# A change to a kernel

A Trainium2 kernel in Tile. Each change is traced through the code before it is run; then its result is given, and at the end why.

## The inputs

From the reference program:

~~~python
D_MODEL = 1024
BATCH = 1
SEQ = 256
DEPTH = 1
EPS = 1e-6
A_GROUPS = 8
A_GROUP_DIM = D_MODEL // A_GROUPS
A_WIDTH = A_GROUPS * A_GROUP_DIM
CHUNK = 128
B_HEADS = 8
B_HEAD_DIM = D_MODEL // 16
B_V_DIM = 2 * B_HEAD_DIM
QK_WIDTH = B_HEADS * 2 * B_HEAD_DIM
B_WIDTH = B_HEADS * B_V_DIM
Q_BLOCK = 128
IN_COLS = 2 * A_WIDTH + 2 * QK_WIDTH + B_WIDTH
N_GROUPS = 4
EXPERTS_PER_GROUP = 8
N_EXPERTS = N_GROUPS * EXPERTS_PER_GROUP
TOP_K = 2
D_EXPERT = D_MODEL // 4
MOE_BLOCK = 128
kernel_name = "hybrid_gmlp_diffattn_hiermoe"
_drawn_inputs = setup_inputs
def setup_inputs(seed: int = 0) -> dict:
    key = jax.random.key(seed)
    ks = jax.random.split(key, 32)
    f32 = jnp.float32
    L, D = DEPTH, D_MODEL
    def nrm(k, shape, scale):
        return jax.random.normal(k, shape, f32) * scale
    def gain(k, shape):
        return 1.0 + 0.02 * jax.random.normal(k, shape, f32)
    return {
        "x": jax.random.normal(ks[0], (BATCH, SEQ, D), f32),
        "norm1_g": gain(ks[1], (L, D)),
        "w_in": nrm(ks[2], (L, D, IN_COLS), D ** -0.5),
        "v_norm_g": gain(ks[3], (L, A_GROUPS, A_GROUP_DIM)),
        "w_s": nrm(ks[4], (L, A_GROUPS, CHUNK, CHUNK), CHUNK ** -0.5),
        "b_s": 1.0 + 0.02 * jax.random.normal(ks[5], (L, A_GROUPS, CHUNK), f32),
        "q_norm_g": gain(ks[6], (L, B_HEAD_DIM)),
        "k_norm_g": gain(ks[7], (L, B_HEAD_DIM)),
        "lambda_q1": nrm(ks[8], (L, B_HEAD_DIM), 0.1),
        "lambda_k1": nrm(ks[9], (L, B_HEAD_DIM), 0.1),
        "lambda_q2": nrm(ks[10], (L, B_HEAD_DIM), 0.1),
        "lambda_k2": nrm(ks[11], (L, B_HEAD_DIM), 0.1),
        "sub_norm_g": gain(ks[12], (L, B_V_DIM)),
        "w_up_a": nrm(ks[13], (L, A_WIDTH, D), A_WIDTH ** -0.5),
        "w_up_b": nrm(ks[14], (L, B_WIDTH, D), B_WIDTH ** -0.5),
        "w_gate": nrm(ks[15], (L, D, 2 * D), D ** -0.5),
        "b_gate": nrm(ks[16], (L, 2 * D), 0.02),
        "w_out": nrm(ks[17], (L, D, D), D ** -0.5),
        "norm2_g": gain(ks[18], (L, D)),
        "w_rg": nrm(ks[19], (L, D, N_GROUPS), D ** -0.5),
        "b_rg": nrm(ks[20], (L, N_GROUPS), 0.01),
        "w_re": nrm(ks[21], (L, D, N_EXPERTS), D ** -0.5),
        "b_re": nrm(ks[22], (L, N_EXPERTS), 0.01),
        "w1": nrm(ks[23], (L, N_EXPERTS, D, D_EXPERT), D ** -0.5),
        "w3": nrm(ks[24], (L, N_EXPERTS, D, D_EXPERT), D ** -0.5),
        "w2": nrm(ks[25], (L, N_EXPERTS, D_EXPERT, D), D_EXPERT ** -0.5),
    }
def setup_inputs(seed=0):
    import zlib
    import numpy as np
    out = dict(_drawn_inputs(seed))
    spreads = {}
    factors = {'v_norm_g': 19.824,
     'b_s': 13.983,
     'q_norm_g': 4.844,
     'k_norm_g': 3.324,
     'lambda_k1': 8.0,
     'lambda_q2': 8.0,
     'sub_norm_g': 17.611,
     'b_gate': 3.571,
     'b_rg': 36.36,
     'b_re': 25.065,
     'norm2_g': 4.641}
    for name, (base, spread) in spreads.items():
        noise = np.random.default_rng([zlib.crc32(name.encode()), seed]).standard_normal(out[name].shape)
        drawn = base * np.exp(spread * noise) if base else spread * noise
        out[name] = __import__('jax').numpy.asarray(drawn.astype(out[name].dtype))
    for name, factor in factors.items():
        out[name] = (out[name] * factor).astype(out[name].dtype)
    return out
~~~

## The kernel

This version passes the check below.

~~~python
import concourse.bass as bass
import concourse.tile as tile
from concourse import mybir
from concourse.masks import make_identity
F32 = mybir.dt.float32
F32R = mybir.dt.float32r
BF16 = mybir.dt.bfloat16
I32 = mybir.dt.int32
U32 = mybir.dt.uint32
AF = mybir.ActivationFunctionType
ALU = mybir.AluOpType
AX = mybir.AxisListType
PSUM = bass.MemoryType.PSUM
P = 128
D = 1024
T = 256
NT = 2
KC = 8
EPS = 1e-6
LAM_INIT = 0.2
NEG = -1.0e30
NWARM = 38
GLO, GPART = (12, 44), 320
LAG = (0, 1, 2, 2, 2, 4, 5, 6, 6, 7, 9)
LAG_QK = (1, 1, 3, 5)
LAG_V = (1, 2, 3, 5, 6)
HEAD0, HS = 2, 3
LAG_U = (1, 2, 2)
NCH0, NCH1, NPOS = 2, 6, (5, 6, 7)
PARK = (5, 7)
AT = (10, 3)
NFIRST, XN_AT = 4, 3
NSLOT = 20
RESERVE = (6, 3, 2, 0, 0, 0, 0, 0, 1)
SL = 32
NW = (20, 10)
LASTW = (128, 128)
QUARTERS = (0, 2, 1, 3)
NGRP = 8
NCH = 12
ROUNDS = T // SL
PV_G1, PV_G2, PV_GV, PV_BG, PV_GQ, PV_GK, PV_GS, PV_N = 0, 8, 16, 24, 40, 41, 42, 43
class Slots:
    def __init__(self, pool, tag, n):
        self.free = []
        self.owner = {}
        self.k = 0
        self.add(pool, tag, n)
    def add(self, pool, tag, n):
        self.free += [(pool, f"{tag}{i}") for i in range(n)]
    def take(self, shape, dtype, name):
        s = self.free.pop(0)
        self.k += 1
        t = s[0].tile(shape, dtype, tag=s[1], name=f"{name}_{self.k}")
        self.owner[id(t)] = (s, t)
        return t
    def drop(self, t):
        s, _ = self.owner.pop(id(t))
        self.free.append(s)
    def give(self, other):
        other.free += self.free
        self.free = []
class Stream:
    def __init__(self, nc, slots, srcs):
        self.nc, self.slots, self.srcs = nc, slots, srcs
        self.ready = []
        self.i = 0
    def pump(self, reserve):
        while self.i < len(self.srcs) and len(self.slots.free) > reserve:
            t = self.slots.take([P, 2048], F32, "w")
            c = 0
            for w in LASTW if self.i == len(self.srcs) - 1 else (256,):
                self.nc.sync.dma_start(t[:, c * 8:(c + w) * 8], self.srcs[self.i][:, c * 8:(c + w) * 8])
                c += w
            self.ready.append(t)
            self.i += 1
    def claim(self):
        t = self.slots.take([P, 2048], F32, "w")
        self.ready.append(t)
        self.i += 1
        return t
    def next(self):
        return self.ready.pop(0)
def trunk(tc, xT_d, xn_d, wf_d, wm_d, wst_d, bs_d, pv_d, rb_d, wr_d, out_d):
    with (
        tc.tile_pool(name="const", bufs=1) as cp,
        tc.tile_pool(name="tmp", bufs=2) as tp,
        tc.tile_pool(name="slots", bufs=1) as sp,
        tc.tile_pool(name="mm", bufs=4, space=PSUM) as mmp,
        tc.tile_pool(name="aux", bufs=4, space=PSUM) as axp,
    ):
        body(tc, cp, sp, tp, mmp, axp, xT_d, xn_d, wf_d, wm_d, wst_d, bs_d, pv_d, rb_d, wr_d, out_d)
def body(tc, cp, sp, tp, mmp, axp, xT_d, xn_d, wf_d, wm_d, wst_d, bs_d, pv_d, rb_d, wr_d, out_d):
    nc = tc.nc
    V, S, G, TE = nc.vector, nc.scalar, nc.gpsimd, nc.tensor
    slots = Slots(sp, "s", NSLOT - 3)
    hl_slots = Slots(sp, "h", 3)
    def mm_ps(name):
        return mmp.tile([P, 512], F32, tag="mm", name=name)
    def ax_ps(name):
        return axp.tile([P, 512], F32, tag="ax", name=name)
    guards = {}
    def open_pool(name, side):
        guards[name] = tc.tile_pool(name=name, bufs=1, side=side, reuse_waits="tile")
        return guards[name].__enter__()
    def close_pool(name):
        guards.pop(name).__exit__(None, None, None)
    fp = open_pool("front", "right")
    qp = open_pool("qk", "left")
    def t1k(shape, name, dt=F32):
        return tp.tile(shape, dt, tag="t1k", name=name, bufs=6)
    def t2k(shape, name):
        return fp.tile(shape, F32, tag="t2k", name=name, bufs=5)
    order = tc.manual_schedule()
    order.__enter__()
    stream = Stream(nc, slots, [wf_d[i] for i in range(40)] + [wm_d[g, c] for g in range(NGRP) for c in range(NCH)])
    pv = cp.tile([P, PV_N], F32, name="pv")
    nc.scalar.dma_start(pv, pv_d)
    xT = slots.take([P, KC, T], F32, "xT")
    xh = slots.take([P, KC, T], F32R, "xh")
    xl = slots.take([P, KC, T], F32R, "xl")
    first = [stream.claim() for _ in range(NFIRST)]
    for i in range(KC):
        nc.sync.dma_start(xT[:, i], xT_d[:, i])
        c = slice(i % 4 * 512, i % 4 * 512 + 512)
        nc.sync.dma_start(first[i // 4][:, c], wf_d[i // 4][:, c])
    xn = slots.take([P, NT, D], F32, "xn")
    for i in range(2, NFIRST):
        if i == XN_AT:
            nc.sync.dma_start(xn, xn_d)
        for c in (slice(0, 1024), slice(1024, 2048)):
            nc.sync.dma_start(first[i][:, c], wf_d[i][:, c])
    wsb = slots.take([P, 2, KC, P], F32, "wsb")
    junk = slots.take([P, 2, D], F32, "junk")
    ones_b = cp.tile([P, P], BF16, name="ones_b")
    V.memset(ones_b, 1.0)
    warm_a = cp.tile([P, 1], F32, name="warm_a")
    V.memset(warm_a, 0.0)
    S.copy(warm_a, warm_a)
    def warm(n):
        wps = ax_ps("wps")
        for _ in range(n):
            TE.matmul(wps[:, :P], ones_b, ones_b, start=True, stop=True)
    warm(NWARM)
    ident = cp.tile([P, P], F32, name="ident")
    make_identity(nc, ident)
    mhalf = cp.tile([P, 16], F32, name="mhalf")
    G.memset(mhalf, -0.5)
    dist = qp.tile([P, 3 * P], F32, name="dist")
    for sl_, base in ((slice(0, P), 0), (slice(P, 3 * P), -P)):
        n = sl_.stop - sl_.start
        G.iota(dist[:, sl_], pattern=[[1, n]], base=base, channel_multiplier=-1, allow_small_or_imprecise_dtypes=True)
        G.affine_select(dist[:, sl_], dist[:, sl_], pattern=[[-1, n]], compare_op=ALU.is_ge, fill=NEG, base=-base, channel_multiplier=1)
    utri = cp.tile([P, P], BF16, name="utri")
    io32 = cp.tile([P, 32], F32, name="io32")
    io32p = cp.tile([P, SL], F32, name="io32p")
    ior = cp.tile([P, ROUNDS - 1], F32, name="ior")
    def load_consts():
        A["lam"] = t1k([P, 256], "lam")
        nc.sync.dma_start(A["lam"], rb_d[0:256].partition_broadcast(P))
    def load_mix():
        nc.sync.dma_start(wsb[:, 0], wst_d)
        nc.sync.dma_start(wsb[:, 1], bs_d.partition_broadcast(P))
    def late_consts():
        G.affine_select(wsb[:, 0], wsb[:, 0], pattern=[[0, KC], [1, P]], compare_op=ALU.is_ge, fill=0.0, base=0, channel_multiplier=-1)
        G.memset(utri, 1.0)
        G.affine_select(utri, utri, pattern=[[1, P]], compare_op=ALU.is_gt, fill=0.0, base=0, channel_multiplier=-1)
        G.iota(io32, pattern=[[1, 32]], base=0, channel_multiplier=0, allow_small_or_imprecise_dtypes=True)
        G.iota(io32p, pattern=[[1, SL]], base=1, channel_multiplier=0, allow_small_or_imprecise_dtypes=True)
        G.iota(ior, pattern=[[SL, ROUNDS - 1]], base=SL, channel_multiplier=0, allow_small_or_imprecise_dtypes=True)
    def rsqrt_g(out, in_, n):
        G.tensor_tensor(out, in_, mhalf[:, :n], ALU.pow)
    ms = cp.tile([P, NT], F32, name="ms")
    r1 = cp.tile([P, NT], F32, name="r1")
    em = cp.tile([P, NT], F32, name="em")
    rbc = fp.tile([P, T], F32, name="rbc")
    nlam = cp.tile([P, 1], F32, name="nlam")
    gqk = cp.tile([P, 1], F32, name="gqk")
    gs = cp.tile([P, 1], F32, name="gs")
    def x_rms():
        for t in range(NT):
            S.activation(junk[:, t], xn[:, t], AF.Square, accum_out=ms[:, t:t + 1])
        V.tensor_scalar(ms, ms, 1.0 / D, EPS, ALU.mult, ALU.add)
        V.tensor_scalar_mul(em, ms, EPS)
        slots.drop(xn)
        slots.drop(junk)
    def x_r1():
        rsqrt_g(r1, ms, NT)
    dgs = []
    def x_diag():
        ones = t1k([P, P], "ones")
        G.memset(ones, 1.0)
        dgs.append(ones)
        for t in range(NT):
            dg = t1k([P, P], f"dg{t}")
            V.tensor_scalar_mul(dg, ident, r1[:, t:t + 1])
            dgs.append(dg)
    def x_rbc():
        rps = ax_ps("rps")
        for t in range(NT):
            TE.matmul(rps[:, t * P:(t + 1) * P], dgs[0], dgs[1 + t], start=True, stop=True)
        V.tensor_copy(rbc, rps[:, :T])
    def gains():
        V.tensor_scalar(gqk, pv[:, PV_GQ:PV_GQ + 1], pv[:, PV_GK:PV_GK + 1], 0.125, ALU.mult, ALU.mult)
        V.tensor_scalar_mul(gs, pv[:, PV_GS:PV_GS + 1], 1.0 - LAM_INIT)
    def small():
        lv = cp.tile([P, 2], F32, name="lv")
        le = cp.tile([P, 2], F32, name="le")
        lj = t1k([P, 64], "lj")
        for i in range(2):
            V.tensor_tensor(lj, A["lam"][:, i * 128:i * 128 + 64], A["lam"][:, i * 128 + 64:i * 128 + 128], ALU.mult)
            V.tensor_reduce(lv[:, i:i + 1], lj, AX.X, ALU.add)
        S.activation(le, lv, AF.Exp)
        V.tensor_scalar(nlam, le[:, 1:2], le[:, 0:1], LAM_INIT, ALU.subtract, ALU.subtract)
    def x_split(kc):
        g = pv[:, PV_G1 + kc:PV_G1 + kc + 1]
        S.activation(xh[:, kc], xT[:, kc], AF.Copy, scale=g)
        V.scalar_tensor_tensor(xl[:, kc], xT[:, kc], g, xh[:, kc].bitcast(F32), ALU.mult, ALU.subtract)
    A = {}
    units = []
    queued = {}
    reserve = [0]
    now = [0]
    def at(k, f):
        queued.setdefault(now[0] + k, []).append(f)
    class Unit:
        def __init__(self, half, mm, pre=None, done=None, res=None):
            self.half, self.mm, self.pre, self.done, self.res = half, mm, pre, done, res
            self.hl = None
    raws = {}
    def drop_hl(t):
        (hl_slots if id(t) in hl_slots.owner else slots).drop(t)
    def split(i, before=None):
        u = units[i]
        if u.half == 0:
            raws["w"] = stream.next()
        raw = raws["w"][:, u.half * 1024:(u.half + 1) * 1024]
        hl = (hl_slots if hl_slots.free else slots).take([P, 2, 1024], F32R, "hl")
        for j, c in enumerate((slice(0, 512), slice(512, 1024)) if i < 2 * NFIRST else (slice(0, 1024),)):
            if before:
                before(j)
            S.copy(hl[:, 0, c], raw[:, c])
            m = c.stop - (GPART if GLO[0] <= i < GLO[1] else 0)
            V.tensor_tensor(hl[:, 1, c.start:m], raw[:, c.start:m], hl[:, 0, c.start:m].bitcast(F32), ALU.subtract)
            if m < c.stop:
                G.tensor_tensor(hl[:, 1, m:c.stop], raw[:, m:c.stop], hl[:, 0, m:c.stop].bitcast(F32), ALU.subtract)
        u.hl = hl
        if u.half == 1:
            slots.drop(raws["w"])
    def mm3_nat(pss, ab, hl, j, kc, ts, first, last):
        wh = hl[:, 0, j * 512:(j + 1) * 512]
        wl = hl[:, 1, j * 512:(j + 1) * 512]
        xs = [[a[kc // 2][:, kc % 2, t * P:(t + 1) * P] if isinstance(a, list) else a[:, kc, t * P:(t + 1) * P] for a in ab] for t in ts]
        for ps, x in zip(pss, xs):
            TE.matmul(ps, x[0], wh, start=first, stop=False)
        for ps, x in zip(pss, xs):
            TE.matmul(ps, x[1], wh, start=False, stop=False)
        for ps, x in zip(pss, xs):
            TE.matmul(ps, x[0], wl, start=False, stop=last)
    def add_nat(ab, name, done, res, pre=None):
        box = {}
        for q in range(4):
            def mm(hl, q=q):
                if q == 0:
                    box["ps"] = [mm_ps(f"{name}{t}") for t in range(NT)]
                for j in range(2):
                    kc = q * 2 + j
                    mm3_nat(box["ps"], ab(), hl, j, kc, range(NT), kc == 0, kc == KC - 1)
            units.append(Unit(q % 2, mm, pre if q == 0 else None, (lambda: done(box["ps"])) if q == 3 else None, res))
    def add_T(ab, name, done, res, pre=None):
        box = {}
        for cc in range(2):
            def mm(hl, cc=cc):
                if cc == 0:
                    box["ps"] = mm_ps(name)
                o = box["ps"][:, cc * T:(cc + 1) * T]
                ah, al = ab()
                for kc in range(KC):
                    wh, wl = hl[:, 0, kc * P:(kc + 1) * P], hl[:, 1, kc * P:(kc + 1) * P]
                    TE.matmul(o, wh, ah[:, kc], start=kc == 0, stop=False)
                    TE.matmul(o, wh, al[:, kc], start=False, stop=False)
                    TE.matmul(o, wl, ah[:, kc], start=False, stop=kc == KC - 1)
            units.append(Unit(cc, mm, pre if cc == 0 else None,
                              (lambda: done(box["ps"].rearrange("p (c t) -> p c t", c=2))) if cc == 1 else None, res))
    def norm_a(pss, name):
        sqs = []
        for t in range(len(pss)):
            sq = t2k([P, 512], f"sq_{name}{t}")
            S.activation(sq, pss[t], AF.Square)
            sqs.append(sq)
        return sqs
    def norm_r(sqs, n, d, scaled, name):
        m = len(sqs)
        ss = tp.tile([P, 2, 8], F32, tag="ss", name=f"ss_{name}")
        f = tp.tile([P, 2, 8], F32, tag="f", name=f"f_{name}")
        for t in range(m):
            V.tensor_reduce(ss[:, t, :n], sqs[t].rearrange("p (n d) -> p n d", n=n), AX.X, ALU.add)
        for t in range(m):
            G.tensor_scalar(ss[:, t, :n], ss[:, t, :n], 1.0 / d, em[:, t:t + 1] if scaled else EPS, ALU.mult, ALU.add)
            rsqrt_g(f[:, t, :n], ss[:, t, :n], n)
        return f
    def norm_b(pss, n, f, name):
        qs = []
        for t in range(len(pss)):
            qn = t2k([P, 512], f"qn_{name}{t}")
            V.tensor_tensor(qn.rearrange("p (n d) -> p n d", n=n), pss[t].rearrange("p (n d) -> p n d", n=n),
                            f[:, t, :n, None].to_broadcast([P, n, 512 // n]), ALU.mult)
            qs.append(qn)
        return qs
    def transpose4(src, name):
        pt = ax_ps(name)
        for i in range(4):
            TE.transpose(pt[:, i * P:(i + 1) * P], src[:, i * P:(i + 1) * P], ident)
        return pt.rearrange("p (n d) -> p n d", n=4)
    def qk_done(pss, which, nb):
        name = f"{which}{nb}"
        st = {}
        def a():
            st["s"] = norm_a(pss, name)
        def r():
            st["f"] = norm_r(st["s"], 8, 64, True, name)
        def b():
            st["q"] = norm_b(pss, 8, st["f"], name)
        def c():
            for t in range(NT):
                pt = transpose4(st["q"][t], f"pt_{name}{t}")
                d = A[which][:, nb * 4:nb * 4 + 4, t * P:(t + 1) * P]
                if which == "q":
                    S.activation(d, pt, AF.Copy, scale=gqk)
                else:
                    S.copy(d, pt)
        for k, f in zip(LAG_QK, (a, r, b, c)):
            at(k, f)
    KL = 3 * P
    TS = (slice(0, P), slice(P, KL))
    def attn_head(h, off):
        st = {}
        def s0():
            sc = st["sc"] = qp.tile([P, 2, KL], F32, tag="t3k", name=f"sc{h}", bufs=2)
            pss = [ax_ps(f"sc{h}{c}") for c in range(2)]
            for t in range(NT):
                for c in range(2):
                    cs = slice(c * 64, c * 64 + 64)
                    TE.matmul(pss[c][:, TS[t]], A["q"][cs, h, t * P:(t + 1) * P], A["k"][cs, h, :(t + 1) * P], start=True, stop=True)
            for c in range(2):
                V.scalar_tensor_tensor(sc[:, c], dist, float(2.0 ** -(h + 1)), pss[c][:, :KL], ALU.mult, ALU.add)
            nm = st["nm"] = tp.tile([P, NT, 2], F32, tag="nm", name=f"nm{h}", bufs=3)
            for t in range(NT):
                V.tensor_reduce(nm[:, t], sc[:, :, TS[t]], AX.X, ALU.max, negate=True)
        def s1():
            sc, nm = st["sc"], st["nm"]
            sm = st["sm"] = tp.tile([P, NT, 2], F32, tag="sm", name=f"sm{h}", bufs=3)
            for t in range(NT):
                for c in range(2):
                    S.activation(sc[:, c, TS[t]], sc[:, c, TS[t]], AF.Exp, bias=nm[:, t, c:c + 1], accum_out=sm[:, t, c:c + 1])
        def s2():
            sc, nm, sm = st["sc"], st["nm"], st["sm"]
            V.reciprocal(sm, sm)
            V.tensor_scalar_mul(nm[:, :, 1], sm[:, :, 1], nlam)
        def s2b():
            sc, nm = st["sc"], st["nm"]
            for t in range(NT):
                S.activation(sc[:, 1, TS[t]], sc[:, 1, TS[t]], AF.Copy, scale=nm[:, t, 1:2])
        def s2c():
            sc, sm = st["sc"], st["sm"]
            for t in range(NT):
                V.scalar_tensor_tensor(sc[:, 0, TS[t]], sc[:, 0, TS[t]], sm[:, t, 0:1], sc[:, 1, TS[t]], ALU.mult, ALU.add)
        def s3():
            sc = st["sc"]
            pa = ax_ps(f"pa{h}")
            for c in range(3):
                TE.transpose(pa[:, c * P:(c + 1) * P], sc[:, 0, c * P:(c + 1) * P], ident)
            aT = st["aT"] = t2k([P, KL], f"aT{h}")
            S.copy(aT, pa[:, :KL])
        def s4():
            aT = st["aT"]
            if h % 2 == 0:
                A["o"] = ax_ps(f"o{h}")
            o_ps = A["o"]
            for t in range(NT):
                o = o_ps[:, ((h % 2) * 2 + t) * P:((h % 2) * 2 + t + 1) * P]
                for c in range(t + 1):
                    TE.matmul(o, aT[:, (t + c) * P:(t + c + 1) * P], A["vb"][:, c, h * P:(h + 1) * P], start=c == 0, stop=c == t)
            if h % 2 == 1:
                st["o"] = o_ps
        def s5():
            st["s"] = norm_a([st["o"]], f"o{h}")
        def s5b():
            st["f"] = norm_r(st["s"], 4, 128, False, f"o{h}")
        def s6():
            st["on"] = norm_b([st["o"]], 4, st["f"], f"o{h}")[0]
        def s7():
            hp = h // 2
            pt = transpose4(st["on"], f"pt_o{h}")
            yh = A["yb"][0][:, hp * 2:hp * 2 + 2].rearrange("p h (t q) -> p (h t) q", t=NT)
            yl = A["yb"][1][:, hp * 2:hp * 2 + 2].rearrange("p h (t q) -> p (h t) q", t=NT)
            S.activation(yh, pt, AF.Copy, scale=gs)
            V.scalar_tensor_tensor(yl, pt, gs, yh.bitcast(F32), ALU.mult, ALU.subtract)
        stages = [s0, s1, s2, s2b, s2c, s3, s4, s5, s5b, s6, s7]
        for k, f in list(zip(LAG, stages))[:11 if h % 2 == 1 else 7]:
            at(off + k, f)
    def vb_done(pss, nb):
        def a():
            for t in range(NT):
                S.activation(A["vb"][:, t, nb * 512:(nb + 1) * 512], pss[t], AF.Copy, scale=r1[:, t:t + 1])
        at(1, a)
        for i in range(4):
            attn_head(nb * 4 + i, HEAD0 + i * HS)
    def v_done(pss, nb):
        st = {}
        def a():
            st["s"] = norm_a(pss, f"v{nb}")
        def r():
            st["f"] = norm_r(st["s"], 4, 128, True, f"v{nb}")
        def b():
            st["v"] = norm_b(pss, 4, st["f"], f"v{nb}")
        def c(t):
            zp = ax_ps(f"z{nb}{t}")
            zz = t2k([P, 4, P], f"zz{nb}{t}")
            for i in range(4):
                TE.matmul(zp[:, i * P:(i + 1) * P], st["v"][t][:, i * P:(i + 1) * P], wsb[:, 0, nb * 4 + i], start=True, stop=True)
            for i in range(4):
                g = nb * 4 + i
                V.scalar_tensor_tensor(zz[:, i], zp[:, i * P:(i + 1) * P], pv[:, PV_GV + g:PV_GV + g + 1], wsb[:, 1, g], ALU.mult, ALU.add)
            G.tensor_tensor(A["zr"][:, nb * 4:nb * 4 + 4, t * P:(t + 1) * P], zz,
                            rbc[:, None, t * P:(t + 1) * P].to_broadcast([P, 4, P]), ALU.mult)
            if nb == 1 and t == 1:
                slots.drop(wsb)
        for k, f in zip(LAG_V, (a, r, b, lambda: c(0), lambda: c(1))):
            at(k, f)
    def u_done(ps, i):
        sl = slice(2 * i, 2 * i + 2)
        y = t2k([P, 2, T], f"y{i}")
        def a():
            V.tensor_tensor(y, ps, A["zr"][:, sl], ALU.mult)
        def s():
            S.copy(A["ya"][0][:, sl], y)
        def b():
            V.tensor_tensor(A["ya"][1][:, sl], y, A["ya"][0][:, sl].bitcast(F32), ALU.subtract)
            if i == 3:
                slots.drop(A["zr"])
        for k, f in zip(LAG_U, (a, s, b)):
            at(k, f)
    def g_done(ps, m, i):
        y = t2k([P, 2, T], f"yg{m}{i}")
        def a():
            V.tensor_tensor(y, ps, rbc[:, None, :].to_broadcast([P, 2, T]), ALU.mult)
        def s():
            for j in range(2):
                c = m * 8 + 2 * i + j
                S.activation(A["g"][m][i][:, j], y[:, j], AF.Sigmoid, bias=pv[:, PV_BG + c:PV_BG + c + 1])
        at(1, a)
        at(2, s)
        if m == 1 and i == 3:
            slots.drop(xh)
            slots.drop(xl)
    def a_done(ps, i):
        def a():
            d = A["g"][0][i]
            V.tensor_tensor(d, d, ps, ALU.mult)
        at(1, a)
        if i == 3:
            slots.drop(A["ya"][0])
            slots.drop(A["ya"][1])
    def b_done(ps, i):
        y = [t1k([P, T], f"ym{i}{j}") for j in range(2)]
        def a():
            for j in range(2):
                V.tensor_tensor(y[j], A["g"][1][i][:, j], ps[:, j], ALU.mult)
            for j in range(2):
                V.tensor_tensor(y[j], y[j], A["g"][0][i][:, j], ALU.add)
            for m in range(2):
                A["mg"][m][i] = A["gm"].tile([P, 2, T], F32R, tag=f"p{m}{i}", name=f"mg{m}{i}")
        def s():
            for j in range(2):
                S.copy(A["mg"][0][i][:, j], y[j])
        def b():
            for j in range(2):
                V.tensor_tensor(A["mg"][1][i][:, j], y[j], A["mg"][0][i][:, j].bitcast(F32), ALU.subtract)
        for k, f in zip(LAG_U, (a, s, b)):
            at(k, f)
        if i == 3:
            for x in A["yb"]:
                slots.drop(x)
    def pre_q():
        A["q"] = qp.tile([P, 8, T], F32, name="qT")
        A["k"] = qp.tile([P, 8, T], F32, name="kT")
    def pre_vb():
        A["vb"] = slots.take([P, NT, D], F32, "vb")
        A["yb"] = [slots.take([P, 8, T], F32R, "ybh"), slots.take([P, 8, T], F32R, "ybl")]
    def pre_v():
        A["zr"] = slots.take([P, 8, T], F32, "zr")
    def pre_u():
        A["ya"] = [slots.take([P, 8, T], F32R, "yah"), slots.take([P, 8, T], F32R, "yal")]
    def pre_ga():
        at(2, swap)
    def swap():
        slots.drop(A["vb"])
        close_pool("qk")
        slots.add(open_pool("extra", "left"), "x", 1)
        xs = slots.take([P, NT, D], F32, "xs")
        nc.sync.dma_start(xs, xn_d)
        def park(half):
            for t in range(NT):
                A["park"][t][half] = ax_ps(f"park{t}{half}")
                S.copy(A["park"][t][half], xs[:, t, half * 512:half * 512 + 512])
            if half == 1:
                slots.drop(xs)
        A["park"] = [[None] * 2 for _ in range(NT)]
        for half in range(2):
            at(PARK[half], lambda half=half: park(half))
        gm = A["gm"] = open_pool("gates", "left")
        A["g"] = [[gm.tile([P, 2, T], F32, tag=f"p{m}{i}", name=f"g{m}{i}") for i in range(4)] for m in range(2)]
        A["mg"] = [[None] * 4 for _ in range(2)]
    X = lambda: (xh, xl)
    YA = lambda: A["ya"]
    YB = lambda: A["yb"]
    MG = lambda: A["mg"]
    for nb in range(2):
        add_nat(X, f"q{nb}", lambda ps, nb=nb: qk_done(ps, "q", nb), RESERVE[0], pre_q if nb == 0 else None)
        add_nat(X, f"k{nb}", lambda ps, nb=nb: qk_done(ps, "k", nb), RESERVE[0])
        add_nat(X, f"vb{nb}", lambda ps, nb=nb: vb_done(ps, nb), RESERVE[1], pre_vb if nb == 0 else None)
    for nb in range(2):
        add_nat(X, f"v{nb}", lambda ps, nb=nb: v_done(ps, nb), RESERVE[2], pre_v if nb == 0 else None)
    for i in range(4):
        add_T(X, f"u{i}", lambda ps, i=i: u_done(ps, i), RESERVE[3], pre_u if i == 0 else None)
    for i in range(4):
        add_T(X, f"ga{i}", lambda ps, i=i: g_done(ps, 0, i), RESERVE[4], pre_ga if i == 0 else None)
    for i in range(4):
        add_T(X, f"gb{i}", lambda ps, i=i: g_done(ps, 1, i), RESERVE[4])
    for i in range(4):
        add_T(YA, f"a{i}", lambda ps, i=i: a_done(ps, i), RESERVE[5], (lambda: at(3, to_router)) if i == 0 else None)
    for i in range(4):
        add_T(YB, f"b{i}", lambda ps, i=i: b_done(ps, i), RESERVE[5])
    ms2 = cp.tile([P, NT, 2], F32, name="ms2")
    r2 = cp.tile([P, NT], F32, name="r2")
    pos_m = cp.tile([P, NT, 32], F32, name="pos_m")
    Mb = cp.tile([P, NT, 32], BF16, name="Mb")
    Mf = cp.tile([P, NT, 32], F32, name="Mf")
    C = cp.tile([P, NT, 32], F32, name="C")
    RT = [dict() for _ in range(NT)]
    A["x1T"] = [[None] * 2 for _ in range(NT)]
    def to_router():
        close_pool("front")
        slots.add(open_pool("extra2", "right"), "z", 1)
        stream.pump(RESERVE[5])
        rp = A["rp"] = open_pool("router", "right")
        rb = A["rb"] = rp.tile([P, 40], F32, name="rb")
        wr = A["wr"] = rp.tile([P, KC, 40], F32, name="wr")
        nc.sync.dma_start(rb, rb_d[256:296].partition_broadcast(P))
        nc.sync.dma_start(wr, wr_d)
        G.memset(rb[:, 4:8], -3.0e38)
        for kc in range(KC):
            G.tensor_scalar_mul(wr[:, kc], wr[:, kc], pv[:, PV_G2 + kc:PV_G2 + kc + 1])
    def add_x(t, half, ps, parts=1):
        n = 512 // parts
        for i in range(parts):
            x1 = A["acc"][:, t, half * 512 + i * n:half * 512 + i * n + n]
            V.tensor_tensor(x1, x1, ps[:, i * n:i * n + n], ALU.add)
        jk = t1k([P, 512], f"jk{t}{half}", BF16)
        S.activation(jk, A["acc"][:, t, half * 512:half * 512 + 512], AF.Square, accum_out=ms2[:, t, half:half + 1])
    def x1_T(t, half, pts):
        x = A["x1T"][t][half] = []
        for j in range(2):
            pt = pts[j]
            for i in range(2):
                c = half * 512 + (2 * j + i) * P
                TE.transpose(pt[:, i * P:(i + 1) * P], A["acc"][:, t, c:c + P], ident)
        for j in range(2):
            name = f"x1T{t}{half}{j}"
            x.append(A["rp"].tile([P, 2, P], F32, name=name) if t == 1 and half == 0 else t1k([P, 2, P], name))
            (S.copy if pts[0].tensor != pts[1].tensor and j == 1 else V.tensor_copy)(x[j], pts[j].rearrange("p (n d) -> p n d", n=2))
    def half_banks(*tiles):
        return [x for p in tiles for x in ([p[:, :256], p[:, 256:]] if len(tiles) == 1 else [p[:, :256]])]
    def o_done(pss):
        def a():
            A["acc"] = slots.take([P, NT, D], F32, "acc")
            for half in range(2):
                for t in range(NT):
                    S.copy(A["acc"][:, t, half * 512:half * 512 + 512], A["park"][t][half])
            for t in range(NT):
                add_x(t, 0, pss[t])
        def b():
            for t in range(NT):
                x1_T(t, 0, half_banks(A["park"][t][0]))
        at(1, a)
        at(3, b)
    def sm(t, n, name, dt=F32):
        x = cp.tile([P, n], dt, name=f"{name}{t}")
        RT[t][name] = x
        return x
    def rms2(t):
        m = sm(t, 1, "m2")
        G.tensor_tensor(m, ms2[:, t, 0:1], ms2[:, t, 1:2], ALU.add)
        G.tensor_scalar(m, m, 1.0 / D, EPS, ALU.mult, ALU.add)
        rsqrt_g(r2[:, t:t + 1], m, 1)
    res = [[None] * 2 for _ in range(NT)]
    def res_init(t, half):
        c = slice(half * 512, half * 512 + 512)
        res[t][half] = mm_ps(f"res{t}{half}")
        TE.matmul(res[t][half], ident, A["acc"][:, t, c], start=True, stop=True)
        S.activation(A["acc"][:, t, c], A["acc"][:, t, c], AF.Copy, scale=r2[:, t:t + 1])
    def logits(t, half):
        if half == 0:
            RT[t]["pl"] = mm_ps(f"lg{t}")
        pl = RT[t]["pl"]
        for kc in range(half * 4, half * 4 + 4):
            TE.matmul(pl[:, :40], A["x1T"][t][half][kc % 4 // 2][:, kc % 2], A["wr"][:, kc], start=kc == 0, stop=kc == KC - 1)
    def choose(t):
        lg, mx, mi, pen, le_, me, ei, m1 = (sm(t, n, name, dt) for name, n, dt in (
            ("lg", 40, F32), ("mx", 8, F32), ("mi", 8, U32), ("pen", 4, F32), ("le_", 32, F32), ("me", 8, F32), ("ei", 8, U32), ("m1", 32, F32)))
        return [
            lambda: V.scalar_tensor_tensor(lg, RT[t]["pl"][:, :40], r2[:, t:t + 1], A["rb"], ALU.mult, ALU.add),
            lambda: V.max(mx, lg[:, 0:8]),
            lambda: V.max_index(mi, mx, lg[:, 0:8]),
            lambda: V.tensor_scalar(pen, io32[:, 0:4], mi[:, 0:1], NEG, ALU.not_equal, ALU.mult),
            lambda: V.tensor_tensor(le_.rearrange("p (g e) -> p g e", g=4), lg[:, 8:40].rearrange("p (g e) -> p g e", g=4),
                                    pen[:, :, None].to_broadcast([P, 4, 8]), ALU.add),
            lambda: V.max(me, le_),
            lambda: V.max_index(ei, me, le_),
            lambda: V.tensor_scalar(m1, io32, ei[:, 0:1], None, ALU.is_equal),
            lambda: V.scalar_tensor_tensor(Mb[:, t], io32, ei[:, 1:2], m1, ALU.is_equal, ALU.add),
            lambda: V.scalar_tensor_tensor(Mf[:, t], io32, ei[:, 1:2], m1, ALU.is_equal, ALU.add),
        ]
    def position(t):
        pp = ax_ps(f"pos{t}")
        for s in range(t):
            TE.matmul(pp[:, :32], ones_b, Mb[:, s], start=s == 0, stop=False)
        TE.matmul(pp[:, :32], utri, Mb[:, t], start=t == 0, stop=True)
        return lambda: V.scalar_tensor_tensor(pos_m[:, t], pp[:, :32], 1.0, Mf[:, t], ALU.add, ALU.mult)
    def weights(t):
        lg, mx, me, m1 = (RT[t][k] for k in ("lg", "mx", "me", "m1"))
        ng = sm(t, 2, "ng")
        V.tensor_scalar_mul(ng[:, 0:1], mx[:, 0:1], -1.0)
        V.tensor_scalar_mul(ng[:, 1:2], me[:, 0:1], -1.0)
        eg = sm(t, 4, "eg")
        w = sm(t, 4, "w")
        S.activation(eg, lg[:, 0:4], AF.Exp, bias=ng[:, 0:1], accum_out=w[:, 0:1])
        S.activation(w[:, 1:2], me[:, 1:2], AF.Exp, bias=ng[:, 1:2])
        V.tensor_scalar(w[:, 2:3], w[:, 1:2], 1.0, w[:, 0:1], ALU.add, ALU.mult)
        V.reciprocal(w[:, 2:3], w[:, 2:3])
        V.tensor_tensor(w[:, 3:4], w[:, 1:2], w[:, 2:3], ALU.mult)
        m2 = t1k([P, 32], f"m2_{t}")
        V.tensor_tensor(m2, Mf[:, t], m1, ALU.subtract)
        V.tensor_scalar_mul(m2, m2, w[:, 3:4])
        V.scalar_tensor_tensor(C[:, t], m1, w[:, 2:3], m2, ALU.mult, ALU.add)
    add_nat(MG, "o0", o_done, RESERVE[8])
    n_front = len(units)
    hls = []
    for q in range(4):
        units.append(Unit(q % 2, None, None, None, 1 if q == 1 else RESERVE[8]))
    def run_split(i):
        split(i)
        stream.pump(units[max(0, min(i - 2, len(units) - 1))].res)
    for i in range(4):
        split(i, lambda j: x_split(2 * i + j))
    slots.drop(xT)
    load_consts()
    at(2, gains)
    at(AT[1], x_rms)
    at(8, small)
    at(AT[0], load_mix)
    at(AT[0] + 3, late_consts)
    at(6, x_r1)
    at(7, x_diag)
    at(9, x_rbc)
    for i in range(n_front):
        now[0] = i
        if units[i].pre:
            units[i].pre()
        if i > 1:
            run_split(i + 2)
        for f in queued.pop(i, []):
            f()
        units[i].mm(units[i].hl)
        drop_hl(units[i].hl)
        if units[i].done:
            units[i].done()
    run_split(n_front + 2)
    tail = [f for k in sorted(queued) for f in queued[k]]
    o1 = [mm_ps(f"o1{t}") for t in range(NT)]
    def o1_mm(t, q):
        for j in range(2):
            kc = 2 * q + j
            mm3_nat([o1[t]], A["mg"], units[n_front + q].hl, j, kc, [t], kc == 0, kc == KC - 1)
    def o1_drop(q):
        drop_hl(units[n_front + q].hl)
        if q > 0:
            hl_slots.give(slots)
            stream.pump(0)
    o1_mm(0, 0)
    o1_mm(1, 0)
    o1_drop(0)
    run_split(n_front + 3)
    tail[0]()
    o1_mm(0, 1)
    o1_mm(1, 1)
    o1_drop(1)
    o1_mm(0, 2)
    tail[1]()
    o1_mm(0, 3)
    add_x(0, 1, o1[0])
    rms2(0)
    logits(0, 0)
    o1_mm(1, 2)
    o1_drop(2)
    x1_T(0, 1, half_banks(A["park"][0][0]))
    o1_mm(1, 3)
    o1_drop(3)
    close_pool("gates")
    slots.add(open_pool("late", "left"), "l", 2)
    stream.pump(0)
    add_x(1, 1, o1[1], 2)
    rms2(1)
    logits(0, 1)
    ch = [choose(t) for t in range(NT)]
    for f in ch[0][:NCH0]:
        f()
    x1_T(1, 1, half_banks(A["park"][1][0], A["park"][0][1]))
    logits(1, 0)
    logits(1, 1)
    res_init(0, 0)
    res_init(1, 0)
    h2 = A["acc"]
    def choice_end(sel, gather0, evac0):
        rest0 = ch[0][NCH1:]
        for f in ch[0][NCH0:NCH1]:
            f()
        for i, f in enumerate(ch[1]):
            f()
            if i < len(rest0):
                rest0[i]()
            if i == NPOS[0]:
                pm = position(0)
                res_init(0, 1)
            if i == NPOS[1]:
                pm()
            if i == NPOS[2]:
                sel([0])
        pm = position(1)
        for part in range(2):
            gather0(0, part)
        pm()
        sel([1])
        close_pool("router")
        A["lp"] = open_pool("gathered", "right")
        for part in range(2):
            gather0(1, part)
            evac0(part)
    def put_out(q):
        o = slots.take([P, NT, 256], F32, "out")
        for t in range(NT):
            src = res[t][q // 2][:, (q % 2) * 256:(q % 2 + 1) * 256]
            if t == 0 and q == QUARTERS[-1]:
                S.copy(o[:, t], src)
            else:
                V.tensor_copy(o[:, t], src)
        nc.sync.dma_start(out_d[0, :, q * 256:(q + 1) * 256].rearrange("(t p) n -> p t n", t=NT), o)
        slots.drop(o)
    def group(g, chunks, done, mid, store):
        es = slice(g * 4, g * 4 + 4)
        st = {"h": [None, None]}
        def sel(ts=range(NT)):
            if 0 in ts:
                st["S"] = t1k([P, NT, 4, SL], f"Sg{g}")
            for t in ts:
                V.tensor_tensor(st["S"][:, t], io32p[:, None, :].to_broadcast([P, 4, SL]),
                                pos_m[:, t, es, None].to_broadcast([P, 4, SL]), ALU.is_equal)
        def gather_mm(ps, i, kc, t, start):
            TE.matmul(ps[:, i * P:(i + 1) * P], h2[:, t, kc * P:(kc + 1) * P], st["S"][:, t].rearrange("p e s -> p (e s)"),
                      start=start, stop=t == NT - 1, skip_group_check=True)
        def gather_T(hf):
            st["h"][hf] = A["lp"].tile([P, 4, P], F32, tag=f"h{hf}", name=f"hT{g}{hf}")
        def gather_out(hf, ps, ks):
            n = len(ks)
            V.tensor_tensor(st["h"][hf][:, ks.start:ks.stop], ps[:, :n * P].rearrange("p (k s) -> p k s", k=n),
                            pv[:, PV_G2 + hf * 4 + ks.start:PV_G2 + hf * 4 + ks.stop, None].to_broadcast([P, n, P]), ALU.mult)
        def gather(hf):
            ps = ax_ps(f"gp{g}{hf}")
            for k in range(4):
                for t in range(NT):
                    gather_mm(ps, k, hf * 4 + k, t, t == 0)
            gather_T(hf)
            gather_out(hf, ps, range(4))
        def gather0(t, part):
            if t == 0:
                st["gp", part] = ax_ps(f"gp{g}0{part}")
            for i in range(2):
                gather_mm(st["gp", part], i, 2 * part + i, t, t == 0 and i == 0)
        def evac0(part):
            if part == 0:
                gather_T(0)
            for i in range(2):
                gather_out(0, st["gp", part][:, i * P:], range(2 * part + i, 2 * part + i + 1))
        def back_a():
            Sw = st["Sw"] = t1k([P, NT, 4, SL], f"Sw{g}")
            for t in range(NT):
                G.tensor_tensor(Sw[:, t], st["S"][:, t], C[:, t, es, None].to_broadcast([P, 4, SL]), ALU.mult)
        def back_b():
            pw = ax_ps(f"pw{g}")
            for t in range(NT):
                TE.transpose(pw[:, t * P:(t + 1) * P], st["Sw"][:, t].rearrange("p e s -> p (e s)"), ident)
            SwT = st["SwT"] = t1k([P, T], f"SwT{g}")
            S.copy(SwT, pw[:, :T])
        def products():
            ps = ax_ps(f"h{g}")
            for kc in range(KC):
                w = chunks()
                for e in range(4):
                    TE.matmul(ps[e * SL:(e + 1) * SL], st["h"][kc // 4][:, kc % 4, e * SL:(e + 1) * SL], w[:, e * 512:(e + 1) * 512],
                              start=kc == 0, stop=kc == KC - 1)
                done()
                if store:
                    warm(NW[0])
                for f in mid.get(kc, ()):
                    f()
            if store:
                warm(NW[1])
            hid = t1k([P, T], f"hid{g}")
            S.activation(hid, ps[:, :256], AF.Silu)
            V.tensor_tensor(hid, hid, ps[:, 256:], ALU.mult)
            pt = ax_ps(f"pt{g}")
            for f in range(2):
                TE.transpose(pt[:, f * P:(f + 1) * P], hid[:, f * P:(f + 1) * P], ident)
            hidT = t1k([P, 2, P], f"hidT{g}")
            V.tensor_copy(hidT, pt[:, :256].rearrange("p (f s) -> p f s", f=2))
            def comb(q, c, yy, end):
                n = yy.shape[1]
                c += q % 2 * 256
                for t in range(NT):
                    TE.matmul(res[t][q // 2][:, c:c + n], st["SwT"][:, t * P:(t + 1) * P], yy,
                              start=False, stop=True, skip_group_check=True)
                if store and end:
                    put_out(q)
            last = None
            for i, q in enumerate(QUARTERS):
                chunk = chunks()
                c = 0
                for n in LASTW if g == NGRP - 1 and i == 3 else (256,):
                    py = ax_ps(f"y{g}{q}{c}")
                    w = chunk[:, c * 8:(c + n) * 8].rearrange("p (e f n) -> p e f n", e=4, f=2)
                    for f in range(2):
                        for e in range(4):
                            TE.matmul(py[e * SL:(e + 1) * SL, :n], hidT[:, f, e * SL:(e + 1) * SL], w[:, e, f],
                                      start=f == 0, stop=f == 1)
                    if c + n == 256:
                        done()
                    if last:
                        comb(*last)
                        last = None
                    yy = t1k([P, n], f"yy{g}{q}{c}")
                    S.copy(yy, py[:, :n])
                    last = (q, c, yy, c + n == 256)
                    if store and i < 2:
                        comb(*last)
                        last = None
                    c += n
                for f in mid.get(KC + i, ()):
                    f()
            if last:
                comb(*last)
        return sel, gather, back_a, back_b, products, gather0, evac0
    def run_groups(next_, done_, first, final):
        mids = [{} for _ in range(NGRP)]
        gr = [group(g, next_, done_, mids[g], final and g == NGRP - 1) for g in range(NGRP)]
        sel, gather, back_a, back_b, _, gather0, evac0 = gr[0]
        if first:
            choice_end(sel, gather0, evac0)
        else:
            sel()
            gather(0)
        mids[0][0] = [lambda: res_init(1, 1)] if first else []
        mids[0][1] = [lambda: gather(1)]
        mids[0][2] = [first] if first else []
        mids[0][3] = [back_a]
        mids[0][6] = [back_b]
        for g in range(NGRP):
            if g + 1 < NGRP:
                sel_, gather_, back_a_, back_b_ = gr[g + 1][:4]
                mids[g][4] = [sel_]
                mids[g][5] = [lambda ga=gather_: ga(0)]
                mids[g][KC + 1] = [lambda ga=gather_: ga(1)]
                mids[g][KC + 2] = [back_a_]
                mids[g + 1][1] = [back_b_]
            gr[g][4]()
    def consume(st):
        box = {}
        def next_():
            box["w"] = st.next()
            return box["w"]
        def done_():
            slots.drop(box["w"])
            st.pump(0)
        return next_, done_
    ci = cp.tile([P, 1], I32, name="ci")
    def rest():
        for t in range(NT):
            weights(t)
        pc = ax_ps("cnt")
        for t in range(NT):
            TE.matmul(pc[:, :32], ones_b, Mb[:, t], start=t == 0, stop=t == NT - 1)
        cm = cp.tile([P, 1], F32, name="cm")
        V.tensor_reduce(cm, pc[:, :32], AX.X, ALU.max)
        cr = cp.tile([P, ROUNDS - 1], F32, name="cr")
        V.tensor_scalar(cr, ior, cm, None, ALU.is_lt)
        cs = cp.tile([P, 1], F32, name="cs")
        V.tensor_reduce(cs, cr, AX.X, ALU.add)
        V.tensor_copy(ci, cs)
    run_groups(*consume(stream), rest, True)
    order.__exit__(None, None, None)
    more = nc.values_load(ci[0:1, 0:1], min_val=0, max_val=ROUNDS - 1)
    with tc.If(more > 0):
        with tc.For_i(0, more, 1):
            V.tensor_scalar(pos_m, pos_m, -float(SL), None, ALU.add)
            st = Stream(nc, slots, [wm_d[g, c] for g in range(NGRP) for c in range(NCH)])
            st.pump(0)
            run_groups(*consume(st), None, False)
        for q in range(4):
            put_out(q)
    for name in ("gathered", "extra2", "late", "extra"):
        close_pool(name)
def prep(i):
    import numpy as np
    A = lambda n: np.asarray(i[n])[0]
    x = A("x")
    C = np.ascontiguousarray
    w_in = A("w_in")
    q, k, vb, v, u = (w_in[:, a:a + 1024] for a in (2048, 3072, 4096, 1024, 0))
    def nat(w, nb):
        return w[:, nb * 512:(nb + 1) * 512].reshape(2, 4, P, 512).transpose(0, 2, 1, 3).reshape(2, P, 2048)
    def tr(w):
        n = w.shape[1] // 256
        return w.reshape(KC, P, n, 2, P).transpose(2, 1, 3, 0, 4).reshape(n, P, 2048)
    gate = A("w_gate")
    wo = A("w_out")
    wf = np.concatenate([nat(q, 0), nat(k, 0), nat(vb, 0), nat(q, 1), nat(k, 1), nat(vb, 1), nat(v, 0), nat(v, 1),
                         tr(u), tr(gate), tr(A("w_up_a")), tr(A("w_up_b")),
                         nat(wo, 0), nat(wo, 1)], 0)
    wm = np.empty((NGRP, NCH, P, 4, 2, 256), np.float32)
    wm[:, :8, :, :, 0] = A("w1").reshape(NGRP, 4, KC, P, 256).transpose(0, 2, 3, 1, 4)
    wm[:, :8, :, :, 1] = A("w3").reshape(NGRP, 4, KC, P, 256).transpose(0, 2, 3, 1, 4)
    w2 = A("w2").reshape(NGRP, 4, 2, P, 4, 256).transpose(0, 4, 3, 1, 2, 5)
    wm[:, 8:] = w2[:, list(QUARTERS)]
    c = 0
    wl = wm[-1, -1].reshape(P, 2048)
    for n in LASTW:
        wl[:, c * 8:(c + n) * 8] = w2[-1, QUARTERS[3]][..., c:c + n].reshape(P, n * 8)
        c += n
    col = lambda n: A(n).reshape(-1, P).T
    pv = np.concatenate([col("norm1_g"), col("norm2_g"), A("v_norm_g").T, col("b_gate"),
                         np.tile(A("q_norm_g"), 2)[:, None], np.tile(A("k_norm_g"), 2)[:, None], A("sub_norm_g")[:, None]], 1)
    z4 = np.zeros(4, np.float32)
    rb = np.concatenate([A("lambda_q1"), A("lambda_k1"), A("lambda_q2"), A("lambda_k2"), A("b_rg"), z4, A("b_re")])
    wr = np.concatenate([A("w_rg"), np.zeros((D, 4), np.float32), A("w_re")], 1).reshape(KC, P, 40).transpose(1, 0, 2)
    d = {
        "xT": x.T.reshape(KC, P, T).transpose(1, 0, 2),
        "xn": x.reshape(NT, P, D).transpose(1, 0, 2),
        "wf": wf,
        "wm": wm.reshape(NGRP, NCH, P, 2048),
        "wst": A("w_s").transpose(2, 0, 1),
        "bs": A("b_s").reshape(1024),
        "pv": pv, "rb": rb, "wr": wr,
    }
    return {k_: C(v_) for k_, v_ in d.items()}
def kernel(**inputs):
    import concourse.bacc as _bacc
    from concourse.bass_utils import run_bass_kernel_spmd as _run
    arrays = prep(inputs)
    nc = _bacc.Bacc("TRN2", target_bir_lowering=False, num_devices=1)
    args = [nc.dram_tensor(f"in_{n}_dram", a.shape, F32, kind="ExternalInput").ap() for n, a in arrays.items()]
    out = nc.dram_tensor("out_0_dram", (1, T, D), F32, kind="ExternalOutput").ap()
    with tile.TileContext(nc) as tc:
        trunk(tc, *args, out)
    r = _run(nc, [{f"in_{n}_dram": a for n, a in arrays.items()}], core_ids=[0])
    return r.results[0]["out_0_dram"]
~~~

## The check

Each version is built for the chip and then run in the instruction-level simulator with its race detector on. The run must end, and the outputs must be finite and agree with the reference within bounds. A version can fail by a data race, a semaphore race, a deadlock, NaN or inf, wrong values, a read of memory that it has not written, or a refusal by the build. The simulator fills memory that was never written with NaN and refuses most reads of bytes that still belong to an earlier tile. Tile gives a tile its slot at its first write; tiles of one tag take their slots in the order in which the code first writes them, while other ready work may be reordered; a deadlock over slots is found when the kernel is built.

## Change 1, to the kernel above

~~~diff
--- before.py
+++ after.py
@@ -26,7 +26,7 @@
 LAG_V = (1, 2, 3, 5, 6)
 HEAD0, HS = 2, 3
 LAG_U = (1, 2, 2)
-NCH0, NCH1, NPOS = 2, 6, (5, 6, 7)
+NCH0, NCH1, NPOS = 0, 0, (7, 8, 9)
 PARK = (5, 7)
 AT = (10, 3)
 NFIRST, XN_AT = 4, 3
@@ -698,12 +698,12 @@
     o1_drop(1)
     o1_mm(0, 2)
     tail[1]()
+    o1_mm(1, 2)
+    o1_drop(2)
     o1_mm(0, 3)
     add_x(0, 1, o1[0])
     rms2(0)
     logits(0, 0)
-    o1_mm(1, 2)
-    o1_drop(2)
     x1_T(0, 1, half_banks(A["park"][0][0]))
     o1_mm(1, 3)
     o1_drop(3)
~~~

### Trace

1. The diff, in order.
   - Hunk 1 changes `NCH0, NCH1, NPOS` from `2, 6, (5, 6, 7)` to `0, 0, (7, 8, 9)`. These constants set how many routing steps of token tile 0 are emitted early, and at which trips of `choice_end` the calls `position(0)`, `pm()` and `sel([0])` occur. Tiles involved: `Mb`, `Mf`, `m1`, `pos_m`, the `lg0` bank and the `pos0` bank.
   - Hunk 2 moves `o1_mm(1, 2)` and `o1_drop(2)` ahead of `o1_mm(0, 3)`. It touches the two `o1` banks, the hl slot of unit `n_front + 2`, and the following `stream.pump(0)`.

2. Hunk 2, accumulation. Does the new order break either group? `o1[0]` receives q = 0, 1, 2, 3 and `o1[1]` receives q = 0, 1, 2, 3, each opened with `kc == 0` at q = 0 and stopped at kc = 7 in q = 3. They are separate `mm_ps` tiles, so separate banks. The Trainium skill's page on PSUM confines the `first_mm` clear to the bank and quadrants written, so interleaving across two banks changes nothing.

3. Hunk 2, slot release. Is any reader of the q = 2 weights left after the drop? The readers are `o1_mm(0, 2)`, which stays earlier, and `o1_mm(1, 2)`, now directly before `o1_drop(2)`. The q = 3 weights come from `run_split(n_front + 3)`, emitted before q = 1. `stream.pump(0)` may now issue its load earlier, but it waits only on matmuls already written above it. `o1_mm(0, 3)` does not need that load. No cycle arises.

4. Hunk 1, early steps. `for f in ch[0][:NCH0]` now runs nothing, so the read of `RT[0]["pl"]` moves to trip 0 of `choice_end`. Can its bank be taken first? The mm tag has 4 buffers and is written in the order o0 (2), o1 (2), lg0, lg1, res00, res10, res01. lg0's slot goes at the earliest to res01, and `res_init(0, 1)` runs at trip `NPOS[0]` = 7. The lg0 read at trip 0 precedes it. res00 and res10 take the o1 slots, whose readers are both `add_x` calls, emitted earlier. `A["rb"]` lives until `close_pool("router")`, which comes after the loop.

5. Hunk 1, trips of the loop. `choose(t)` returns 10 lambdas: index 7 writes `m1`, index 8 writes `Mb[:, t]`, index 9 writes `Mf[:, t]`. Now `rest0 = ch[0][0:]` has 10 entries and `ch[0][0:0]` is empty. Each trip runs `f()`, then `rest0[i]()`, then the NPOS tests.
   - Trip 0: the two `lg` writes.
   - Trip 5: both `me` tiles were written by trip 5; no NPOS test is met.
   - Trip 7: both `m1` tiles are written, then `position(0)` runs.
   - Trip 8: `Mb[:, 1]` and `Mb[:, 0]` are written, then `pm()`.
   - Trip 9: `Mf[:, 1]` and `Mf[:, 0]` are written, then `sel([0])`.

6. Who has written `Mb[:, 0]` when `position(0)` is emitted? It issues `TE.matmul(pp[:, :32], utri, Mb[:, t], start=t == 0, stop=True)` with t = 0. The only writer of that half is `choose(0)` index 8, which runs one trip later. `Mb[:, 1]` is also written first in trip 8. `Mb` is a single-use `cp` tile with no memset, so no byte of it has a writer before this read. As a check on the old constants: `rest0 = ch[0][6:]` put index 8 at trip 2 and index 9 at trip 3, ahead of `position(0)` at trip 5.

7. Could scheduling put the write first? The dependency is derived from program order, so the later write becomes a write after this read. It cannot supply the read. The failure does not vary by schedule.

8. `pm()` at trip 8 reads `Mf[:, 0]` in `V.scalar_tensor_tensor(pos_m[:, t], pp[:, :32], 1.0, Mf[:, t], ...)`. Index 9 writes it at trip 9, so this is a second read before any write. `sel([0])` at trip 9 would then use a `pos_m[:, 0]` built from both. `position(1)` is after the loop, where all of `Mb` is written.

9. Weighing: the hunk 2 move closes, with each hl reader ahead of its drop. Hunk 1 holds a certain fault, first met at the `utri` by `Mb[:, 0]` matmul. Its operand has no bytes written and, since a slot comes at first write, not even a slot. NaN in the output would only be a consequence. The forecast is a read of never-written memory, whether it is reported during the build or in simulation.

Verdict before the run: it reads memory that it has not written, or goes out of bounds (chance of passing: 2 in 100).

### Result

The version read memory that it had not written, or went out of bounds.

~~~text
RuntimeError: Attempt to read data for sbuf tensor Mb_185 (id: 36) accessed memory that's uninitialized
~~~

## Trying a fix

Step 6 found it: `Mb_185` is `Mb`, whose half `Mb[:, 0]` the `position(0)` matmul reads at trip 7, one trip before its only writer. Step 8 names the same slip in `pm()` with `Mf[:, 0]`. Only `NPOS` needs mending, to trips 8, 9 and 9.

~~~diff
--- before.py
+++ after.py
@@ -27,5 +27,5 @@
 HEAD0, HS = 2, 3
 LAG_U = (1, 2, 2)
-NCH0, NCH1, NPOS = 0, 0, (7, 8, 9)
+NCH0, NCH1, NPOS = 0, 0, (8, 9, 9)
 PARK = (5, 7)
 AT = (10, 3)
~~~

At trip 8 `rest0[8]` writes `Mb[:, 0]` before `position(0)`. At trip 9 `rest0[9]` writes `Mf[:, 0]`, and the tests then run `pm()` before `sel([0])`. All three indices stay inside the 10 trips. `res_init(0, 1)` still follows the `lg0` read of trip 0, and the order of first writes in the `mm`, `ax` and `t1k` tags is unchanged. The remaining risk is an unseen fault behind the moved `o1_mm(1, 2)`, which looks small. Chance of passing: 95 in 100.

The patched version passed the check.

The patched version passed, which confirms that `NPOS` at (8, 9, 9) is enough in the simulator; it was not run on a chip. The patch cures the fault, since both reads now follow their writers. It gives up one trip of earliness for `position(0)`, `res_init(0, 1)` and `pm()`. By the code, `NCH1 = 1` with the changed `NPOS` kept would also do, untested. No run tested hunk 2 alone.

## Why change 1 failed

The deciding rule is in the code's order: a read emitted before its producer takes no value from it, because the later write can only be ordered after the read. Before the change, `NCH1 = 6` let `rest0` begin near the end of the list, so the writes of both masks ran several trips ahead of their readers.

A chip would be harmed too (not run): the matmul would take leftover SBUF bytes as the choice mask, and tile 0's slot positions, hence its expert gathers, would be built from them.

The trace in hindsight. The forecast was right, for the real cause. Step 6, resting on step 5's trip table, decided it, and both hold. Step 9's "not even a slot" goes further than the evidence, since the message names a placed sbuf tensor with an id, but nothing rests on it. The second early read, of `Mf[:, 0]` in `pm()` at trip 8, is real by the code but was masked by the first failure, so no run showed it. The patched version mends both, and keeps the moved `o1_mm(1, 2)` and `o1_drop(2)`, so its simulator pass agrees with steps 2 and 3.

To carry over. When constants shift where a hand-interleaved list of steps is emitted, tabulate each trip's writes and check that every consumer placed by trip number comes after the step that produces its operand, within the same trip as well.
